# Adaptive-norm layer stack with gated feed-forwards, window pooling and gated linear recurrence

A Trainium2 kernel in raw Bass, and a series of changes to it. Each change is traced through the code, then its result is given.

Each engine runs a hardware loop over `DEPTH` layers, and semaphores with per-layer thresholds order the engines. Weights pass through three slots: the scalar engine writes `w_hi`, the vector engine writes the remainder `w_lo`, and the tensor engine waits on `lo_split` before using a unit. Nine modulation vectors per layer are formed in PSUM banks 6 and 7, copied to `part`, transposed by `ada_turn`, and added to their bias by `finish_vector` (for `SC1`, its second half only). The vector engine orders its own dependent steps with `Own`, whose count per layer must equal `VECTOR_STEPS`. After the loop the last normalised rows are scaled, transposed, copied out of PSUM and stored.

## The inputs

The reference program's inputs, by name, type and shape:

~~~text
x_prompt: float32 [1, 256, 1024]
x_sample: float32 [8, 1, 1024]
state_pool: float32 [2, 8, 15, 512]
state_conv: float32 [2, 8, 3, 512]
state_rglru: float32 [2, 8, 512]
c_prompt: float32 [1, 1024]
c_sample: float32 [8, 1024]
w_ada: float32 [2, 1024, 9216]
b_ada: float32 [2, 9216]
ffn1_wgu: float32 [2, 1024, 5376]
ffn1_wdown: float32 [2, 2688, 1024]
w_in: float32 [2, 1024, 1536]
w_out: float32 [2, 1024, 1024]
w_pool: float32 [2, 4, 128, 128]
pool_scale: float32 [2, 512]
conv_w: float32 [2, 4, 512]
conv_b: float32 [2, 512]
w_rg_a: float32 [2, 8, 64, 64]
b_rg_a: float32 [2, 512]
w_rg_x: float32 [2, 8, 64, 64]
b_rg_x: float32 [2, 512]
lru_lambda: float32 [2, 512]
ffn2_wgu: float32 [2, 1024, 5376]
ffn2_wdown: float32 [2, 2688, 1024]
ln_g: float32 [2, 3, 1024]
ln_b: float32 [2, 3, 1024]
~~~

## The kernel

This version passes the check below. Parts that the changes do not touch are left out, as marked.

~~~python
from contextlib import ExitStack
import concourse.bass as bass
from concourse import mybir
from concourse.alu_op_type import AluOpType as ALU
ACT = mybir.ActivationFunctionType
F32 = mybir.dt.float32
F32R = mybir.dt.float32r
AX_X = mybir.AxisListType.X
P = 128
SLOTS = 3
ADA_SLOTS = 4
WINDOWS = (2, 4, 8, 16)
VECTOR_STEPS = 176
class Own:
    def __init__(self, eng, sem):
        self.eng, self.sem, self.base, self.n = eng, sem, 0, 0
    def did(self, ins):
        ins.then_inc(self.sem, 1)
        self.n += 1
    def wait(self):
        self.eng.wait_ge(self.sem, self.base + self.n)
    def then(self, ins):
        self.did(ins)
        self.wait()
def trunk(nc: bass.Bass, x_prompt, x_sample, state_pool, state_conv, state_rglru, c_prompt, c_sample,
# ... lines 26 to 28 left out
    DEPTH, D, _ = w_in.shape
    TP = x_prompt.shape[1]
    B = x_sample.shape[0]
    T = TP + B
    DT = D // P
    FT = ffn1_wdown.shape[1] // P
    WT = pool_scale.shape[1] // P
    BUF = state_pool.shape[2]
    CW = conv_w.shape[1]
    NMOD = w_ada.shape[2] // D
    HD = w_rg_a.shape[2]
    C = 1 + B
    ALPHA = (2 * DEPTH) ** 0.25
    EPS = 1e-5 / ALPHA ** 2
    LRU_C = 8.0
    assert (TP, DT, FT, WT, CW, HD, BUF) == (256, 8, 21, 4, 4, 64, 15)
    UP_UNITS, DOWN_UNITS, IN_UNITS, OUT_UNITS = FT, 12, 6, 6
    UNITS = 2 * (UP_UNITS + DOWN_UNITS) + IN_UNITS + OUT_UNITS
    UP = (0, UP_UNITS + DOWN_UNITS + IN_UNITS + OUT_UNITS)
    DOWN = (UP[0] + UP_UNITS, UP[1] + UP_UNITS)
    IN = DOWN[0] + DOWN_UNITS
    OUT = IN + IN_UNITS
    ROUNDS = UNITS // SLOTS
    assert UNITS % SLOTS == 0
    OUT_PLAN = [(0, 2, 0), (2, 3, 0), (5, 3, 0), (5, 3, 1), (2, 3, 1), (0, 2, 1)]
    S1, SC1, G1, S2, SC2, G2, S3, SC3, G3 = range(NMOD)
    CHUNKS = 4
    HALVES = 2
    PIECES = 4
    N_PARAM = 17
    with ExitStack() as ctx:
        def sb(name, shape, dt=F32, c=ctx):
            return c.enter_context(nc.sbuf_tensor(name, shape, dt))
        def sem(name):
            return ctx.enter_context(nc.semaphore(name))
# ... lines 64 to 121 left out
        wg = sb("wg", [P, 2, WT, P])
        bank = [ctx.enter_context(nc.psum_tensor(f"bank{i}", [P, 512], F32)) for i in range(8)]
        ADA_PART = (6, 7)
        ADA_OUT = [(6, 6)] * NMOD
        ADA_OUT[S1], ADA_OUT[SC1] = (3, 3), (6, 5)
        MEAN, VAR = 4, 5
        GATE_BANKS = (4, 5, 0, 1, 4, 5, 0, 1)
        bias_mod = pT[:, 0:NMOD * DT].rearrange("p (v m) -> p v m", v=NMOD)
        ln_gT = pT[:, NMOD * DT:NMOD * DT + 3 * DT].rearrange("p (v m) -> p v m", v=3)
        ln_bT = pT[:, NMOD * DT + 3 * DT:NMOD * DT + 6 * DT].rearrange("p (v m) -> p v m", v=3)
        pscT, cbT, baT, bxT, lamT = (qT[:, WT * i:WT * (i + 1)] for i in (0, 5, 6, 7, 8))
        cwT = qT[:, WT:5 * WT].rearrange("p (k m) -> p k m", k=CW)
        c8, nc8 = sp[:, 0], sp[:, 1]
# ... lines 135 to 206 left out
        def _(sync):
            with sync.Fori(0, DEPTH) as l:
# ... lines 209 to 222 left out
                def load_ada(v, chunks=range(CHUNKS)):
                    for c in chunks:
                        sync.wait_ge(ada_used, l * (NMOD * CHUNKS) + (v * CHUNKS + c + 1))
                        sync.dma_start(ada_raw[:, c], ada_view[l, v, c // 2, c % 2]).then_inc(ada_landed[c], 16)
                def load_gate_ups(f, first, end=UP_UNITS // SLOTS):
                    with sync.Fori(first, end) as r:
                        for j in range(SLOTS):
                            load_gate_up(f, r * SLOTS + j, r * SLOTS + (UP[f] + j), j)
                def load_downs(f, first=0, end=DOWN_UNITS // SLOTS):
                    with sync.Fori(first, end) as pair:
                        for third in range(3):
                            load_down(f, pair, third, pair * SLOTS + (DOWN[f] + third))
# ... lines 235 to 262 left out
                load_ada(SC3, (2, 3))
                for j in range(SLOTS):
                    load_gate_up(1, j, UP[1] + j, j)
                load_ada(G3)
                load_gate_ups(1, 1)
                load_downs(1)
            y_view = y_prompt.rearrange("o (a p) d -> p (o a) d", p=P)
            for a in (0, D // 2):
                sync.wait_ge(fin_read, 2 * ((a + D // 2) // P))
                sync.dma_start(y_view[:, :, a:a + D // 2], x_rows[:, :, a:a + D // 2]).then_inc(y_stored, 16)
            sync.dma_start(y_sample.rearrange("b o d -> (b o) d"), ys_rows[:]).then_inc(y_stored, 16)
            sync.wait_ge(y_stored, 48)
        @block.gpsimd
        def _(pool):
            pool.memset(ident[:], 0.0).then_inc(consts, 1)
            pool.memset(mean_w[:], 1.0 / D).then_inc(consts, 1)
            pool.memset(cT[:], 0.0).then_inc(consts, 1)
            pool.memset(eps[:], EPS).then_inc(consts, 1)
# ... lines 281 to 293 left out
            with pool.Fori(0, DEPTH) as l:
                def load(dst, src):
                    pool.dma_start(dst, src).then_inc(param_landed, 16)
                lw = lambda a: a[l].rearrange("(r c) -> r c", c=P)
                nb, nl = NMOD * DT, 3 * DT
# ... lines 299 to 309 left out
                for k, a in enumerate((w_rg_a, w_rg_x)):
                    for e in range(2):
                        heads = a[l].rearrange("(m e) i j -> e i m j", e=2)[e]
                        load(wg[HD * e:HD * (e + 1), k, :, HD * e:HD * (e + 1)], heads)
                pool.dma_start(pool_sample[l, :, 0:BUF - 1], state_pool[l, :, 1:BUF]).then_inc(stored, 16)
                pool.dma_start(conv_sample[l, :, 0:CW - 2], state_conv[l, :, 1:CW - 1]).then_inc(stored, 16)
                for i, (g, b) in enumerate(((last_ln[:, 0], last_ln[:, 1]), (ln_gT[:, 0], ln_bT[:, 0]),
                                            (ln_gT[:, 1], ln_bT[:, 1]))):
# ... lines 318 to 334 left out
        def _(pe):
            def transpose_rows(out, rows):
                return pe.transpose(out, rows, ident[0:rows.shape[0], 0:rows.shape[0]])
# ... lines 338 to 352 left out
            def layer(l):
                def unit_ready(unit):
                    pe.wait_ge(lo_split, l * UNITS + unit + (1 + SLOTS))
# ... lines 356 to 362 left out
                def weight(slot, i):
                    return w_hi[:, slot, i * P:(i + 1) * P], w_lo[:, slot, i * P:(i + 1) * P]
                def ada_part(v, h):
                    if h == 0 and v != SC1:
                        pe.wait_ge(mod_read, l * NMOD + (v + 1))
                    pe.wait_ge(part_ready, l * (NMOD * HALVES) + (v * HALVES + h + 1))
                    for k in range(DT):
                        c = 2 * h + k // 4
                        if k % 4 == 0:
                            pe.wait_ge(ada_landed[c], (l * NMOD + (v + 1)) * 16)
                        for g in range(4):
                            mm = pe.matmul(bank[ADA_PART[h]][32 * g:32 * g + 32, 0:P], cT[:, k, :],
                                           ada_raw[:, c, k % 4, g * P:(g + 1) * P], start=k == 0, stop=k == DT - 1,
                                           tile_position=(0, 32 * g))
                        if k % 4 == 3:
                            mm.then_inc(ada_used, 1)
                def ada_turn(v, h):
                    pe.wait_ge(part_ready, l * (NMOD * HALVES) + (v * HALVES + h + 3))
                    mm = pe.transpose(bank[ADA_OUT[v][h]][:, (h + 1) * P:(h + 2) * P], part[:, h], ident[:])
                    if h:
                        mm.then_inc(mod_out, 1)
                    elif v == SC1:
                        mm.then_inc(half_out, 1)
                def ada_rest(v):
                    ada_part(v, 1)
                    ada_turn(v, 0)
                    ada_turn(v, 1)
                def ada(v):
                    ada_part(v, 0)
                    ada_rest(v)
                def mean(i):
                    pe.wait_ge(sums_ready, l * 3 + (i + 1))
                    pe.matmul(bank[MEAN][:, 0:T], mean_w[:], zsum[:], start=True, stop=True).then_inc(stat_out, 1)
                def variance(i):
                    for m in range(DT):
                        if m % 2 == 0:
                            pe.wait_ge(squared, l * (3 * DT // 2) + (i * DT // 2 + m // 2 + 1))
                        mm = pe.matmul(bank[VAR][:, 0:T], mean_w[:], sq[:, m], start=m == 0, stop=m == DT - 1)
                    mm.then_inc(stat_out, 1)
                def norm_beside(i, v, after):
                    ada_part(v, 0)
                    mean(i)
                    ada_rest(v)
                    variance(i)
                    ada_part(after, 0)
                    if i == 0:
                        ada_part(after, 1)
                def keep_warm(n):
                    for _ in range(n):
                        pe.matmul(bank[ADA_PART[1]][:, 0:P], ident[:], ident[:], start=True, stop=True)
                def inputs_ready(first, k):
                    pe.wait_ge(m_ready, l * (3 * DT + 2) + (first + k + 1))
                def down_pair(f, pair, gate):
                    for third in range(3):
                        unit_ready(DOWN[f] + 3 * pair + third)
                        pe.wait_ge(h_ready, l * (2 * FT) + (f * FT + 7 * (third + 1) + 1))
                        if third == 0:
                            pe.wait_ge(up_read, l * (2 * FT) + (f * FT + FT - 2 + min(pair, 1) + 3))
                            pe.wait_ge(pair_read, l * 8 + (f * 4 + pair + 1))
                        for i in range(2):
                            for k in range(7):
                                mm = product(bank[2 * (pair % 2) + i][:, 0:T], *weight(third, 2 * k + i),
                                             h_hi[:, 7 * third + k], h_lo[:, 7 * third + k],
                                             third == 0 and k == 0, third == 2 and k == 6)
                        mm.then_inc(units_done, 1)
                        if pair == 0 and third == 0:
                            ada_turn(gate, 0)
                            ada_turn(gate, 1)
                def feed_forward(f, vectors):
                    with pe.Fori(0, UP_UNITS // SLOTS) as r:
                        for j in range(SLOTS):
                            if j == 0 and f == 0:
                                pe.wait_ge(prep_read, l * 2 + 2)
                            if j == 1 and f == 1:
                                pe.wait_ge(rows_ready, l * 3 + 3)
                            unit_ready(r * SLOTS + (UP[f] + j))
                            turn = l * (2 * FT) + r * SLOTS + (f * FT + j + 1)
                            pe.wait_ge(gate_read, turn)
                            if j == 0:
                                pe.wait_ge(up_read, turn)
                                for k in range(DT):
                                    inputs_ready(f * (2 * DT + 2), k)
                                    product(bank[2 * j][:, 0:T], *weight(j, k), m_hi[:, k], m_lo[:, k],
                                            k == 0, k == DT - 1, gate_done)
                                    product(bank[2 * j + 1][:, 0:T], *weight(j, DT + k), m_hi[:, k], m_lo[:, k],
                                            k == 0, k == DT - 1, units_done)
                                continue
                            for k in range(DT):
                                product(bank[2 * j][:, 0:T], *weight(j, k), m_hi[:, k], m_lo[:, k],
                                        k == 0, k == DT - 1, gate_done)
                            pe.wait_ge(up_read, turn)
                            for k in range(DT):
                                product(bank[2 * j + 1][:, 0:T], *weight(j, DT + k), m_hi[:, k], m_lo[:, k],
                                        k == 0, k == DT - 1, units_done)
                    if f == 0:
                        ada_part(vectors[0], 0)
                    ada_part(vectors[0], 1)
                    for pair in range(4):
                        down_pair(f, pair, vectors[0])
                        if pair == 1 and len(vectors) > 1:
                            ada(vectors[1])
                ada(S1)
                ada_part(SC1, 0)
# ... lines 466 to 477 left out
                def recurrence_gates():
                    pe.wait_ge(xc_ready, l + 1)
                    pe.wait_ge(in_read, l * 4 + 4)
                    for i, b in enumerate(GATE_BANKS):
                        if i >= 4:
                            pe.wait_ge(sig_done, l * (2 * WT) + i - 3)
                        pe.matmul(bank[b][:, 0:T], wg[:, i // WT, i % WT, :], xc[:, i % WT, :],
                                  start=True, stop=True).then_inc(gate_mm, 1)
                for u in range(IN_UNITS):
                    if u == 1:
                        ada_turn(G2, 0)
                        ada_turn(G2, 1)
                    if u == 5:
                        recurrence_gates()
                        pe.wait_ge(sig_done, l * (2 * WT) + 6)
                    unit_ready(IN + u)
                    if u == 3:
                        pe.wait_ge(in_read, l * 4 + 1)
                    steps = [(i, k) for i in range(2) for k in range(DT)]
                    if u == 0:
# ... lines 498 to 505 left out
                pe.wait_ge(sig_done, (l + 1) * (2 * WT))
                for g in range(WT):
                    if g == 2:
                        pe.wait_ge(gates_read, l * 2 + 1)
                    pe.matmul(bank[g][:, 0:T], wp[:, g, :], z[:, g, :], start=True, stop=True)\
                      .then_inc(pool_mm, 1)
                ada(S3)
                pe.wait_ge(ypool_done, l * WT + WT)
                pe.wait_ge(gates_read, l * 2 + 2)
                for i, (m0, n, kh) in enumerate(OUT_PLAN):
                    unit_ready(OUT + i)
                    if i == 2:
                        pe.wait_ge(mod_read, l * NMOD + (S3 + 2))
                    if i % 3 == 0:
                        inputs_ready(2 * DT, kh)
                    for m in range(n):
                        for k in range(4):
                            mm = product(bank[m0 + m][:, 0:T], *weight(i % SLOTS, k * n + m),
                                         m_hi[:, 4 * kh + k], m_lo[:, 4 * kh + k],
                                         kh == 0 and k == 0, kh == 1 and k == 3)
                    mm.then_inc(units_done, 1)
                def turn_rows():
                    for b, src, a, n in ((2, up, TP, BUF + B), (3, ul, TP, CW - 1 + B), (4, hs, TP - 1, 1 + B)):
                        for m in range(WT):
                            t = pe.transpose(bank[b][0:n, m * P:(m + 1) * P], src[:, m, a:a + n], ident[:])
                        t.then_inc(rows_out, 1)
                pe.wait_ge(out_read, l * 3 + 1)
                norm_beside(1, SC3, G3)
                turn_rows()
                feed_forward(1, [G3])
                keep_warm(8)
                mean(2)
                keep_warm(6)
                variance(2)
            with pe.Fori(0, DEPTH) as l:
                layer(l)
            for m in range(DT):
                pe.wait_ge(final_x, m + 1)
                b = bank[m]
                for a in range(TP // P):
                    pe.transpose(b[:, a * P:(a + 1) * P], x[:, m, a * P:(a + 1) * P], ident[:])
                pe.transpose(b[0:B, TP:TP + P], x[:, m, TP:T], ident[:]).then_inc(fin_out, 1)
        @block.scalar
        def _(act):
            act.dma_start(c_rows[0:1, :], c_prompt).then_inc(c_landed, 16)
            act.dma_start(c_rows[1:C, :], c_sample).then_inc(c_landed, 16)
            act.dma_start(xs_rows[:], x_sample.rearrange("b o d -> (b o) d")).then_inc(x_landed, 16)
            act.dma_start(x_rows[:], x_prompt.rearrange("o (a p) d -> p (o a) d", p=P)).then_inc(x_landed, 16)
            act.wait_ge(c_landed, 32)
            act.activation(c_rows[:], c_rows[:], ACT.Silu).then_inc(c_silu, 1)
            def layer(l):
                def split(unit, rounds, slot):
                    act.wait_ge(w_landed[slot], (l * ROUNDS + rounds + 1) * 32)
                    act.wait_ge(units_done, l * UNITS + unit + 1)
                    act.activation(w_hi[:, slot], raw[:, slot], ACT.Copy).then_inc(hi_split, 1)
                def split_at(unit):
                    split(unit, unit // SLOTS, unit % SLOTS)
                def ada_copy(v, halves=(0, 1)):
                    for h in halves:
                        act.wait_ge(ada_used, l * (NMOD * CHUNKS) + (v * CHUNKS + 2 * h + 2 + ADA_SLOTS))
                        act.activation(part[:, h], bank[ADA_PART[h]][:, 0:P], ACT.Copy).then_inc(part_ready, 1)
                def norm(i, v):
                    act.activation(spare[:], eps[:], ACT.Sqrt)
                    if v is not None:
                        ada_copy(v, (0,))
                    for g in range(DT // 2):
                        act.wait_ge(centred, l * (3 * DT // 2) + (i * DT // 2 + g + 1))
                        act.activation(sq[:, 2 * g:2 * g + 2], z[:, 2 * g:2 * g + 2], ACT.Square).then_inc(squared, 1)
                    if v is not None:
                        ada_copy(v, (1,))
                    act.wait_ge(stat_out, l * 6 + (2 * i + 2))
                    act.activation(rstd[:], bank[VAR][:, 0:T], ACT.Sqrt, bias=eps[:]).then_inc(std_ready, 1)
                def modulate(i, piece, m0=0, n=DT):
                    def full(m):
                        act.wait_ge(normed, l * (3 * DT) + (i * DT + m + 1))
                        act.activation(sq[:, m, 0:TP], z[:, m, 0:TP], ACT.Identity, scale=coef[:, 0, m, 0:1],
                                       bias=coef[:, 1, m, 0:1]).then_inc(m_full, 1)
                    def high(m):
                        act.wait_ge(m_full, l * (3 * DT) + (i * DT + m + 1))
                        act.activation(m_hi[:, m], sq[:, m], ACT.Copy).then_inc(m_hi_done, 1)
                    act.wait_ge(coef_ready, l * PIECES + (piece + 1))
                    full(m0)
                    act.wait_ge(sample_full, l * PIECES + (piece + 1))
                    high(m0)
                    full(m0 + 1)
                    for m in range(m0 + 2, m0 + n):
                        full(m)
                        high(m - 1)
                    high(m0 + n - 1)
                def feed_forward(f, vectors):
                    with act.Fori(0, UP_UNITS // SLOTS) as r:
                        for j in range(SLOTS):
                            n = UP[f] + j + 2
                            split(r * SLOTS + n, r + n // SLOTS, n % SLOTS)
                            turn = l * (2 * FT) + r * SLOTS + (f * FT + j + 1)
                            act.wait_ge(gate_done, turn)
                            act.activation(gate_act[:], bank[2 * j][:, 0:T], ACT.Silu).then_inc(gate_read, 1)
                            act.wait_ge(up_read, turn + 3)
                            act.activation(h_hi[:, r * SLOTS + j], h_full[:], ACT.Copy).then_inc(h_hi_done, 1)
                    ada_copy(vectors[0])
                    for i in range(DOWN_UNITS - (2 if f else 0)):
                        split_at(DOWN[f] + i + 2)
                        if i == 1 and f == 0:
                            act.wait_ge(lam_ready, l + 1)
                            act.activation(sp[:, 4], sp[:, 3], ACT.Exp).then_inc(lam_exp, 1)
                        if i == 5 and len(vectors) > 1:
                            ada_copy(vectors[1])
# ... lines 613 to 617 left out
                modulate(0, 1, 4, 4)
                split_at(1)
                feed_forward(0, [G1, S2])
                norm(0, SC2)
                modulate(1, 2)
                for i in range(IN_UNITS):
                    if i == 1:
                        ada_copy(G2)
                    if i < 5:
                        split_at(IN + i + 2)
                    if i >= 4:
                        act.wait_ge(x_ready, l * (3 * DT) + 2 * DT)
                        act.wait_ge(units_done, l * UNITS + IN + i + 1 + SLOTS)
# ... lines 631 to 634 left out
                    if i == 4:
                        for n, gb in enumerate(GATE_BANKS):
# ... lines 637 to 639 left out
                            act.activation(dst[:, m], bank[gb][:, 0:T], ACT.Sigmoid,
                                           bias=b[:, m:m + 1]).then_inc(sig_done, 1)
                        act.wait_ge(sig_done, (l + 1) * (2 * WT))
                        for m in range(WT):
# ... lines 644 to 655 left out
                ada_copy(S3, (0,))
                act.wait_ge(ratio_ready, l + 1)
                act.activation(rg[:], tt[:], ACT.Sqrt).then_inc(root_done, 1)
                ada_copy(S3, (1,))
                act.wait_ge(gates_read, l * 2 + 2)
                act.activation(z[:, WT:], z[:, WT:], ACT.Gelu_apprx_tanh).then_inc(gelu_done, 1)
                split_at(OUT + 2)
                act.wait_ge(ylru_done, l + 1)
                act.activation(m_hi[:, WT:], z[:, WT:], ACT.Copy).then_inc(m_hi_done, 1)
                for i in range(1, OUT_UNITS):
                    split_at(OUT + i + 2)
                norm(1, SC3)
                modulate(2, 3)
                feed_forward(1, [G3])
                norm(2, None)
            with act.Fori(0, DEPTH) as l:
                layer(l)
            for m in range(DT):
                act.wait_ge(normed, DEPTH * (3 * DT) + m + 1)
                act.activation(x[:, m], z[:, m], ACT.Identity, scale=ln_gT[:, 2, m:m + 1],
                               bias=ln_bT[:, 2, m:m + 1]).then_inc(final_x, 1)
        @block.vector
        def _(dve):
            own = Own(dve, vector_steps)
            n_consts = 6 + WT + sum(w - 1 for w in WINDOWS)
            dve.wait_ge(consts, n_consts)
            own.did(dve.memset(last_ln[:, 0], 1.0))
# ... lines 683 to 686 left out
            for m in range(DT):
                dve.wait_ge(init_out, 2 + m)
                dve.tensor_copy(z[:, m], bank[1 + m % 4][:, 0:T]).then_inc(normed, 1)
            prologue = own.n
            def layer(l):
                own.base, own.n = l * VECTOR_STEPS + prologue, 0
                def split(unit, slot):
                    dve.wait_ge(hi_split, l * UNITS + unit + 1)
                    dve.tensor_tensor(w_lo[:, slot], raw[:, slot], w_hi[:, slot].bitcast(F32), ALU.subtract)\
                       .then_inc(lo_split, 1)
                def half_turned(v, h):
                    return bank[ADA_OUT[v][h]][:, (h + 1) * P:(h + 2) * P]\
                        .rearrange("p (m c) -> p m c", c=32)[:, :, 0:C]
                def bias(v, m0, n):
                    return bias_mod[:, v, m0:m0 + n].unsqueeze(2).broadcast_to([P, n, C])
                def finish_vector(v):
                    dve.wait_ge(mod_out, l * NMOD + (v + 1))
                    if v == SC1:
                        dve.tensor_tensor(mod[:, v, 4:8], half_turned(v, 1), bias(v, 4, 4), ALU.add).then_inc(mod_read, 1)
                    else:
                        both = bank[ADA_OUT[v][0]][:, P:3 * P].rearrange("p (m c) -> p m c", c=32)[:, :, 0:C]
                        dve.tensor_tensor(mod[:, v], both, bias(v, 0, DT), ALU.add).then_inc(mod_read, 1)
                    if v in (G1, G2, G3):
                        factor = (1.0 if v == G2 else 0.5) / ALPHA
                        dve.wait_ge(mod_read, l * NMOD + (v + 2))
                        own.did(dve.tensor_scalar(mod[:, v], mod[:, v], factor, factor, ALU.mult, ALU.add))
                def coefficients(shift, scale, g, b, m0=0, n=DT):
                    own.wait()
                    t = slice(m0, m0 + n)
                    g, b = (a[:, t].unsqueeze(2).broadcast_to([P, n, C]) for a in (g, b))
                    own.then(dve.tensor_tensor(coef[:, 1, t], mod[:, scale, t], b, ALU.mult))
                    own.did(dve.tensor_tensor(coef[:, 1, t], coef[:, 1, t], mod[:, shift, t], ALU.add))
                    dve.tensor_tensor(coef[:, 0, t], mod[:, scale, t], g, ALU.mult).then_inc(coef_ready, 1)
                def modulate_samples(piece, m0=0, n=DT):
                    t = slice(m0, m0 + n)
                    dve.wait_ge(coef_ready, l * PIECES + (piece + 1))
                    own.then(dve.tensor_tensor(sq[:, t, TP:T], z[:, t, TP:T], coef[:, 0, t, 1:C], ALU.mult))
                    dve.tensor_tensor(sq[:, t, TP:T], sq[:, t, TP:T], coef[:, 1, t, 1:C], ALU.add)\
                       .then_inc(sample_full, 1)
                def split_input(i, m0=0, n=DT):
                    for m in range(m0, m0 + n):
                        dve.wait_ge(m_hi_done, l * (3 * DT + 2) + (m + 1 + (0, DT, 2 * DT + 2)[i]))
                        dve.tensor_tensor(m_lo[:, m], sq[:, m], m_hi[:, m].bitcast(F32), ALU.subtract)\
                           .then_inc(m_ready, 1)
                def residual(tiles, gate, read, first, last):
                    own.wait()
                    for m, b in tiles:
                        dve.wait_ge(x_ready, l * (3 * DT) + ({G1: 0, G2: DT, G3: 2 * DT}[gate] + m + 1))
                        own.did(dve.scalar_tensor_tensor(z[:, m, 0:TP], bank[b][:, 0:TP], mod[:, gate, m, 0:1],
                                                         x[:, m, 0:TP], ALU.mult, ALU.add))
# ... lines 737 to 744 left out
                    for m, _ in tiles:
# ... lines 746 to 749 left out
                        else:
                            dve.tensor_tensor(zsum[:], zsum[:], z[:, m], ALU.add).then_inc(sums_ready, 1)
                def norm(i, shift=None, scale=None, units=()):
                    dve.wait_ge(stat_out, l * 6 + (2 * i + 1))
                    for g in range(DT // 2):
                        a = 2 * g
                        dve.tensor_tensor(z[:, a:a + 2], z[:, a:a + 2],
                                          bank[MEAN][:, 0:T].unsqueeze(1).broadcast_to([P, 2, T]),
                                          ALU.subtract).then_inc(centred, 1)
                    for unit in units:
                        split(unit, unit % SLOTS)
                    if scale is not None:
                        finish_vector(scale)
                        dve.wait_ge(mod_read, l * NMOD + (scale + 2))
                        coefficients(shift, scale, ln_gT[:, i], ln_bT[:, i])
                    dve.wait_ge(centred, (l * 3 + (i + 1)) * (DT // 2))
                    dve.wait_ge(std_ready, l * 3 + (i + 1))
                    own.did(dve.reciprocal(rstd[:], rstd[:]))
                    own.wait()
                    for m in range(DT):
                        o = dve.tensor_tensor(z[:, m, 0:TP], z[:, m, 0:TP], rstd[:, 0:TP], ALU.mult)
                        if m == 0:
                            own.did(o)
                            dve.tensor_tensor(z[:, :, TP:T], z[:, :, TP:T],
                                              rstd[:, TP:T].unsqueeze(1).broadcast_to([P, DT, B]), ALU.mult)\
                               .then_inc(normed, 1)
                            if scale is not None:
                                dve.wait_ge(normed, l * (3 * DT) + ((i + 1) * DT + 1))
                                modulate_samples(i + 2)
                        else:
                            o.then_inc(normed, 1)
                def negative_lambda():
                    own.did(dve.tensor_scalar(sp[:, 2], lamT, -1.0, None, ALU.mult))
                    own.wait()
                    dve.tensor_tensor(sp[:, 3], sp[:, 2], lamT, ALU.min).then_inc(lam_ready, 1)
                    dve.wait_ge(lam_ready, l + 1)
                def softplus():
# ... lines 787 to 800 left out
                def feed_forward(f, gate, between):
                    with dve.Fori(0, UP_UNITS // SLOTS) as r:
                        for j in range(SLOTS):
                            n = UP[f] + j + 2
                            split(r * SLOTS + n, n % SLOTS)
                            turn = l * (2 * FT) + r * SLOTS + (f * FT + j + 1)
                            dve.wait_ge(units_done, l * UNITS + r * SLOTS + (UP[f] + j + 1 + SLOTS))
                            dve.wait_ge(gate_read, turn + 3)
                            dve.wait_ge(h_ready, turn)
                            dve.tensor_tensor(h_full[:], gate_act[:], bank[2 * j + 1][:, 0:T], ALU.mult)\
                               .then_inc(up_read, 1)
                            dve.wait_ge(h_hi_done, turn)
                            dve.tensor_tensor(h_lo[:, r * SLOTS + j], h_full[:],
                                              h_hi[:, r * SLOTS + j].bitcast(F32), ALU.subtract)\
                               .then_inc(h_ready, 1)
                    for i in range(DOWN_UNITS):
                        n = DOWN[f] + i + 2
                        if n < UNITS and i < DOWN_UNITS - 1:
                            split(n, n % SLOTS)
                        if i == 0 and f == 0:
                            negative_lambda()
                        if i == 1:
                            finish_vector(between[0])
                        if i == 3 and f == 0:
                            softplus()
                        if i == 5 and len(between) > 1:
                            finish_vector(between[1])
                        if i % 3 == 2:
                            pair = i // 3
                            dve.wait_ge(units_done, l * UNITS + (DOWN[f] + i + 1 + SLOTS))
                            residual([(2 * pair + i, 2 * (pair % 2) + i) for i in range(2)], gate,
                                     (pair_read, l * 8 + (f * 4 + pair + 1 + 2)), 0, DT - 1)
                split(0, 0)
                dve.wait_ge(prep_out, l + 1)
                own.did(dve.tensor_copy(pT[:], bank[1][:, 128:248]))
                own.wait()
                scales = bias_mod[:, SC1::SC2 - SC1]
                own.did(dve.tensor_scalar(scales, scales, 1.0, None, ALU.add))
# ... lines 839 to 867 left out
                split(1, 1)
                feed_forward(0, G1, [G1, S2])
                norm(0, S2, SC2, [IN + 1])
                split_input(1)
                own.did(dve.memset(up[:, :, 0:BUF], 0.0))
                own.did(dve.memset(ul[:, :, 0:CW - 1], 0.0))
                def convolve():
                    for m in range(WT):
                        own.did(dve.tensor_scalar(xc[:, m, 0:TP], ul[:, m, 0:TP], cwT[:, 0, m:m + 1], cbT[:, m:m + 1],
                                                  ALU.mult, ALU.add))
                    own.did(dve.tensor_copy(uls[:, :, :, CW - 1], ul[:, :, CW - 1 + TP:]))
                    own.wait()
                    for k in range(1, CW):
                        for m in range(WT):
                            own.did(dve.scalar_tensor_tensor(xc[:, m, 0:TP], ul[:, m, k:k + TP], cwT[:, k, m:m + 1],
                                                             xc[:, m, 0:TP], ALU.mult, ALU.add))
                        own.wait()
                    taps = cwT.rearrange("p k m -> p m k").unsqueeze(2).broadcast_to([P, WT, B, CW])
                    own.then(dve.tensor_tensor(prod[:], uls[:], taps, ALU.mult))
                    own.then(dve.tensor_reduce(small[:], prod[:], AX_X, ALU.add))
                    dve.tensor_tensor(xc[:, :, TP:T], small[:], cbT.unsqueeze(2).broadcast_to([P, WT, B]), ALU.add)\
                       .then_inc(xc_ready, 1)
                def window_sums():
                    own.wait()
                    dve.wait_ge(in_read, l * 4 + 2)
                    own.then(dve.tensor_tensor(win_a[:, :, 1:TP + BUF], up[:, :, 1:TP + BUF], up[:, :, 0:TP + BUF - 1],
                                               ALU.add))
                    for g, (dst, src) in ((1, (win_b, win_a)), (2, (win_a, win_b)), (3, (win_b, win_a))):
                        w = WINDOWS[g]
                        own.then(dve.tensor_tensor(dst[:, g:WT, w - 1:TP + BUF], src[:, g:WT, w - 1:TP + BUF],
                                                   src[:, g:WT, w // 2 - 1:TP + BUF - w // 2], ALU.add))
                def windows():
                    dve.wait_ge(x_ready, l * (3 * DT) + 2 * DT)
                    own.wait()
                    own.did(dve.tensor_copy(us[:, :, :, BUF], up[:, :, BUF + TP:]))
                    for g, w in enumerate(WINDOWS):
                        own.did(dve.scalar_tensor_tensor(z[:, g, 0:TP], (win_a, win_b)[g % 2][:, g, BUF:BUF + TP], 1.0 / w,
                                                         up[:, g, BUF:BUF + TP], ALU.mult, ALU.subtract))
                    own.wait()
                    for g, w in enumerate(WINDOWS):
                        own.did(dve.tensor_tensor(z[:, g, 0:16], (win_a, win_b)[g % 2][:, g, BUF:BUF + 16],
                                                  inv_head[:, g], ALU.mult))
                        own.did(dve.tensor_reduce(small[:, g], us[:, g, :, BUF + 1 - w:BUF + 1], AX_X, ALU.add))
                    own.wait()
                    own.did(dve.tensor_tensor(z[:, 0:WT, 0:16], z[:, 0:WT, 0:16], up[:, :, BUF:BUF + 16], ALU.subtract))
                    for g, w in enumerate(WINDOWS):
# ... lines 914 to 916 left out
                            own.did(o)
                    o.then_inc(pooled_ready, 1)
                for i in range(4):
                    split(IN + i + 2, (IN + i + 2) % SLOTS)
                    if i == 2:
                        window_sums()
                    dve.wait_ge(units_done, l * UNITS + (IN + i + 1 + SLOTS))
                    dst, pad = ((up, BUF), (ul, CW - 1))[i // 2]
                    m = 2 * (i % 2)
                    own.did(dve.tensor_copy(dst[:, m, pad:pad + T], bank[2 * (i % 3)][:, 0:T]))
                    dve.tensor_copy(dst[:, m + 1, pad:pad + T], bank[2 * (i % 3) + 1][:, 0:T])\
                       .then_inc(in_read, 1)
                dve.wait_ge(in_read, l * 4 + 4)
                convolve()
                finish_vector(G2)
                split(OUT, OUT % SLOTS)
                windows()
                dve.wait_ge(sig_done, (l + 1) * (2 * WT))
                own.did(dve.tensor_tensor(ig[:], ig[:], xc[:], ALU.mult))
                dve.wait_ge(decay_done, (l + 1) * (2 * WT))
                own.then(dve.tensor_tensor(rg[:], av[:], av[:], ALU.mult))
                dve.scalar_tensor_tensor(tt[:], rg[:], 1.0, tt[:], ALU.add, ALU.mult).then_inc(ratio_ready, 1)
                own.did(dve.tensor_tensor(hs[:, :, TP:T], av[:, :, TP:T], h0[:], ALU.mult))
                dve.wait_ge(m_hi_done, l * (3 * DT + 2) + (2 * DT + 1))
# ... lines 941 to 947 left out
                                                   ALU.mult, ALU.add))
                own.then(dve.tensor_tensor(hs[:, :, TP:T], hs[:, :, TP:T], ig[:, :, TP:T], ALU.add))
                own.wait()
                finish_vector(S3)
                dve.wait_ge(gelu_done, l + 1)
                dve.tensor_tensor(z[:, WT:], z[:, WT:], hs[:], ALU.mult).then_inc(ylru_done, 1)
                split(OUT + 2, (OUT + 2) % SLOTS)
                dve.wait_ge(m_hi_done, l * (3 * DT + 2) + (2 * DT + 2))
                dve.tensor_tensor(m_lo[:, WT:], z[:, WT:], m_hi[:, WT:].bitcast(F32), ALU.subtract)\
                   .then_inc(m_ready, 1)
                for i, (m0, n, kh) in enumerate(OUT_PLAN):
                    if 0 < i < OUT_UNITS - 2:
                        split(OUT + i + 2, (OUT + i + 2) % SLOTS)
                    if kh:
                        dve.wait_ge(units_done, l * UNITS + (OUT + i + 1 + SLOTS))
                        residual([(m, m) for m in range(m0, m0 + n)], G2, (out_read, l * 3 + (i - 2)), 5, 1)
                def turn_rows():
                    for i, (b, n) in enumerate(((2, BUF + B), (3, CW - 1 + B), (4, 1 + B))):
                        dve.wait_ge(rows_out, l * 3 + i + 1)
                        dve.tensor_copy(s_rows[32 * i:32 * i + n, :], bank[b][0:n, :]).then_inc(rows_ready, 1)
                norm(1, S3, SC3, [UP[1], UP[1] + 1])
                split_input(2)
                turn_rows()
                feed_forward(1, G3, [G3])
                norm(2)
                assert own.n == VECTOR_STEPS, own.n
            with dve.Fori(0, DEPTH) as l:
                layer(l)
            for m in range(DT):
                dve.wait_ge(fin_out, m + 1)
                dve.tensor_copy(ys_rows[:, m * P:(m + 1) * P], bank[m][0:B, TP:TP + P]).then_inc(fin_read, 1)
                dve.tensor_copy(x_rows[:, :, m * P:(m + 1) * P],
                                bank[m][:, 0:TP].rearrange("p (a d) -> p a d", a=2)).then_inc(fin_read, 1)
_INS = ['x_prompt', 'x_sample', 'state_pool', 'state_conv', 'state_rglru', 'c_prompt', 'c_sample', 'w_ada', 'b_ada',
        'ffn1_wgu', 'ffn1_wdown', 'w_in', 'w_out', 'w_pool', 'pool_scale', 'conv_w', 'conv_b', 'w_rg_a', 'b_rg_a',
        'w_rg_x', 'b_rg_x', 'lru_lambda', 'ffn2_wgu', 'ffn2_wdown', 'ln_g', 'ln_b']
def kernel(**inputs):
    import numpy as _np
    import concourse.bacc as _bacc
# ... lines 987 to 995 left out
    for name in _INS:
        a = _np.ascontiguousarray(inputs[name])
        arrays[f"in_{name}_dram"] = a
        args.append(nc.dram_tensor(f"in_{name}_dram", a.shape, _mybir.dt.from_np(a.dtype), kind="ExternalInput").ap())
    for i, shape in enumerate(outs):
        args.append(nc.dram_tensor(f"out_{i}_dram", shape, _mybir.dt.float32, kind="ExternalOutput").ap())
# ... lines 1002 to 1005 left out
~~~

## The check

Each version is built for the chip and then run in the instruction-level simulator with its race detector on. The run must end, and the outputs must be finite and agree with the reference within bounds. A version can fail by a data race (a PSUM bank conflict among them), a semaphore race, a deadlock, NaN or inf, wrong values, a read of memory that it has not written, or a refusal by the build. The simulator fills memory that was never written with NaN and refuses most reads of bytes that still belong to an earlier tile.

## Change 1, to the kernel above

~~~diff
--- before.py
+++ after.py
@@ -766,18 +766,12 @@
                     dve.wait_ge(std_ready, l * 3 + (i + 1))
                     own.did(dve.reciprocal(rstd[:], rstd[:]))
                     own.wait()
+                    own.then(dve.tensor_tensor(z[:, :, TP:T], z[:, :, TP:T],
+                                               rstd[:, TP:T].unsqueeze(1).broadcast_to([P, DT, B]), ALU.mult))
                     for m in range(DT):
-                        o = dve.tensor_tensor(z[:, m, 0:TP], z[:, m, 0:TP], rstd[:, 0:TP], ALU.mult)
-                        if m == 0:
-                            own.did(o)
-                            dve.tensor_tensor(z[:, :, TP:T], z[:, :, TP:T],
-                                              rstd[:, TP:T].unsqueeze(1).broadcast_to([P, DT, B]), ALU.mult)\
-                               .then_inc(normed, 1)
-                            if scale is not None:
-                                dve.wait_ge(normed, l * (3 * DT) + ((i + 1) * DT + 1))
-                                modulate_samples(i + 2)
-                        else:
-                            o.then_inc(normed, 1)
+                        dve.tensor_tensor(z[:, m, 0:TP], z[:, m, 0:TP], rstd[:, 0:TP], ALU.mult).then_inc(normed, 1)
+                        if m == 1 and scale is not None:
+                            modulate_samples(i + 2)
                 def negative_lambda():
                     own.did(dve.tensor_scalar(sp[:, 2], lamT, -1.0, None, ALU.mult))
                     own.wait()
~~~

The change moves the `rstd` scaling of the sample columns of `z` ahead of the loop over `m` in `norm`, orders it by `own.then`, and calls `modulate_samples` after tile 1. Two things are to be checked: whether every reader of `z[:, :, TP:T]` is ordered after that scaling, and whether the counts of `own` and `normed` per layer match what their waits and `VECTOR_STEPS` expect.

`own.then` calls `did` and then `wait`, so the vector engine issues nothing further until the scaling of `z[:, :, TP:T]` has completed. `modulate_samples(i + 2)` is issued behind that wait, so its read of `z[:, t, TP:T]` finds scaled columns; `coef_ready` still guards `coef`. Other engines learn of a tile through `normed`, as in `act.wait_ge(normed, DEPTH * (3 * DT) + m + 1)`. All eight increments of a `norm` now sit on products issued behind `own.then`, so any of them implies finished sample columns.

Formerly the tile 0 product counted in `own` and the sample product carried the first `normed` increment; the two have exchanged roles. From the reciprocal on, `own` counts that step, the sample product and, with a `scale`, the one `own.then` of `modulate_samples`: three, or two in `norm(2)`, as before, so `VECTOR_STEPS` stays 176. `normed` gains 8 per `norm` and 24, or `3 * DT`, per layer, with tile `m` giving increment `m + 1`. `sample_full` follows tile 1 without a wait on the scalar engine, so `high(m0)` is served.

Verdict: it passes the check.

Result: the version passed the check.

## Change 2, to the kernel above

~~~diff
--- before.py
+++ after.py
@@ -125,6 +125,7 @@
         ADA_OUT = [(6, 6)] * NMOD
         ADA_OUT[S1], ADA_OUT[SC1] = (3, 3), (6, 5)
         MEAN, VAR = 4, 5
+        FIN_BANKS = 8
         GATE_BANKS = (4, 5, 0, 1, 4, 5, 0, 1)
         bias_mod = pT[:, 0:NMOD * DT].rearrange("p (v m) -> p v m", v=NMOD)
         ln_gT = pT[:, NMOD * DT:NMOD * DT + 3 * DT].rearrange("p (v m) -> p v m", v=3)
@@ -266,12 +267,11 @@
                 load_ada(G3)
                 load_gate_ups(1, 1)
                 load_downs(1)
-            y_view = y_prompt.rearrange("o (a p) d -> p (o a) d", p=P)
-            for a in (0, D // 2):
-                sync.wait_ge(fin_read, 2 * ((a + D // 2) // P))
-                sync.dma_start(y_view[:, :, a:a + D // 2], x_rows[:, :, a:a + D // 2]).then_inc(y_stored, 16)
+            sync.wait_ge(fin_read, DT)
+            y_rows = z[:].rearrange("p m t -> p (m t)")[:, 0:2 * D].rearrange("p (a d) -> p a d", a=2)
+            sync.dma_start(y_prompt.rearrange("o (a p) d -> p (o a) d", p=P), y_rows).then_inc(y_stored, 16)
             sync.dma_start(y_sample.rearrange("b o d -> (b o) d"), ys_rows[:]).then_inc(y_stored, 16)
-            sync.wait_ge(y_stored, 48)
+            sync.wait_ge(y_stored, 32)
         @block.gpsimd
         def _(pool):
             pool.memset(ident[:], 0.0).then_inc(consts, 1)
@@ -541,7 +541,9 @@
                 layer(l)
             for m in range(DT):
                 pe.wait_ge(final_x, m + 1)
-                b = bank[m]
+                b = bank[m % FIN_BANKS]
+                if m >= FIN_BANKS:
+                    pe.wait_ge(fin_read, m - FIN_BANKS + 1)
                 for a in range(TP // P):
                     pe.transpose(b[:, a * P:(a + 1) * P], x[:, m, a * P:(a + 1) * P], ident[:])
                 pe.transpose(b[0:B, TP:TP + P], x[:, m, TP:T], ident[:]).then_inc(fin_out, 1)
@@ -973,11 +975,12 @@
                 assert own.n == VECTOR_STEPS, own.n
             with dve.Fori(0, DEPTH) as l:
                 layer(l)
+            y_rows = z[:].rearrange("p m t -> p (m t)")[:, 0:2 * D].rearrange("p (a d) -> p a d", a=2)
+            dve.wait_ge(final_x, DT)
             for m in range(DT):
                 dve.wait_ge(fin_out, m + 1)
-                dve.tensor_copy(ys_rows[:, m * P:(m + 1) * P], bank[m][0:B, TP:TP + P]).then_inc(fin_read, 1)
-                dve.tensor_copy(x_rows[:, :, m * P:(m + 1) * P],
-                                bank[m][:, 0:TP].rearrange("p (a d) -> p a d", a=2)).then_inc(fin_read, 1)
+                dve.tensor_copy(y_rows[:, :, m * P:(m + 1) * P], bank[m % FIN_BANKS][:, 0:TP].rearrange("p (a d) -> p a d", a=2))
+                dve.tensor_copy(ys_rows[:, m * P:(m + 1) * P], bank[m % FIN_BANKS][0:B, TP:TP + P]).then_inc(fin_read, 1)
 _INS = ['x_prompt', 'x_sample', 'state_pool', 'state_conv', 'state_rglru', 'c_prompt', 'c_sample', 'w_ada', 'b_ada',
         'ffn1_wgu', 'ffn1_wdown', 'w_in', 'w_out', 'w_pool', 'pool_scale', 'conv_w', 'conv_b', 'w_rg_a', 'b_rg_a',
         'w_rg_x', 'b_rg_x', 'lru_lambda', 'ffn2_wgu', 'ffn2_wdown', 'ln_g', 'ln_b']
~~~

The change gathers the final prompt rows in a view of `z` in place of `x_rows`, stores them with one DMA, and increments `fin_read` once per tile. Two things are to be checked: whether all reads of `z` have ended before `y_rows` overwrites it, and whether `fin_read` at `DT` covers both copies of every tile before the stores read them.

In `norm(2)` the vector engine scales `z` and increments `normed` for each tile. The scalar engine's closing loop waits `DEPTH * (3 * DT) + m + 1`, reads `z[:, m]` into `x[:, m]` and increments `final_x`. The vector engine now passes `dve.wait_ge(final_x, DT)` before its first copy into `y_rows`, so all eight reads, and the `normed` writes they waited for, have ended. The closing transposes read `x`, so reusing `z` does not touch their input. The view takes `2 * D` = 2048 columns, and `z` holds 8 tiles of more than 256, so it fits.

For each `m` the vector engine waits `fin_out` at `m + 1`, copies into `y_rows`, then copies into `ys_rows` with the single `fin_read` increment. The Trainium skill's PSUM page calls the VectorE queue strict FIFO, so that increment stands behind both copies, and `DT` = 8 means sixteen copies done. Both stores are issued behind `sync.wait_ge(fin_read, DT)`, and two stores add 32 to `y_stored`. `FIN_BANKS` is 8, so no bank is reused and `m >= FIN_BANKS` never holds.

Verdict: it passes the check.

Result: the version passed the check.

## Change 3, to the kernel above

This one passes the check and is taken as given; later changes start from it.

~~~diff
--- before.py
+++ after.py
@@ -399,14 +399,20 @@
                             pe.wait_ge(squared, l * (3 * DT // 2) + (i * DT // 2 + m // 2 + 1))
                         mm = pe.matmul(bank[VAR][:, 0:T], mean_w[:], sq[:, m], start=m == 0, stop=m == DT - 1)
                     mm.then_inc(stat_out, 1)
+                def turn_rows():
+                    for b, src, a, n in ((2, up, TP, BUF + B), (3, ul, TP, CW - 1 + B), (4, hs, TP - 1, 1 + B)):
+                        for m in range(WT):
+                            t = pe.transpose(bank[b][0:n, m * P:(m + 1) * P], src[:, m, a:a + n], ident[:])
+                        t.then_inc(rows_out, 1)
                 def norm_beside(i, v, after):
                     ada_part(v, 0)
                     mean(i)
                     ada_rest(v)
                     variance(i)
                     ada_part(after, 0)
-                    if i == 0:
-                        ada_part(after, 1)
+                    if i == 1:
+                        turn_rows()
+                    ada_part(after, 1)
                 def keep_warm(n):
                     for _ in range(n):
                         pe.matmul(bank[ADA_PART[1]][:, 0:P], ident[:], ident[:], start=True, stop=True)
@@ -456,7 +462,7 @@
                                         k == 0, k == DT - 1, units_done)
                     if f == 0:
                         ada_part(vectors[0], 0)
-                    ada_part(vectors[0], 1)
+                        ada_part(vectors[0], 1)
                     for pair in range(4):
                         down_pair(f, pair, vectors[0])
                         if pair == 1 and len(vectors) > 1:
@@ -509,11 +515,15 @@
                         pe.wait_ge(gates_read, l * 2 + 1)
                     pe.matmul(bank[g][:, 0:T], wp[:, g, :], z[:, g, :], start=True, stop=True)\
                       .then_inc(pool_mm, 1)
-                ada(S3)
+                ada_part(S3, 0)
+                ada_part(S3, 1)
                 pe.wait_ge(ypool_done, l * WT + WT)
                 pe.wait_ge(gates_read, l * 2 + 2)
                 for i, (m0, n, kh) in enumerate(OUT_PLAN):
                     unit_ready(OUT + i)
+                    if i == 1:
+                        ada_turn(S3, 0)
+                        ada_turn(S3, 1)
                     if i == 2:
                         pe.wait_ge(mod_read, l * NMOD + (S3 + 2))
                     if i % 3 == 0:
@@ -524,14 +534,8 @@
                                          m_hi[:, 4 * kh + k], m_lo[:, 4 * kh + k],
                                          kh == 0 and k == 0, kh == 1 and k == 3)
                     mm.then_inc(units_done, 1)
-                def turn_rows():
-                    for b, src, a, n in ((2, up, TP, BUF + B), (3, ul, TP, CW - 1 + B), (4, hs, TP - 1, 1 + B)):
-                        for m in range(WT):
-                            t = pe.transpose(bank[b][0:n, m * P:(m + 1) * P], src[:, m, a:a + n], ident[:])
-                        t.then_inc(rows_out, 1)
                 pe.wait_ge(out_read, l * 3 + 1)
                 norm_beside(1, SC3, G3)
-                turn_rows()
                 feed_forward(1, [G3])
                 keep_warm(8)
                 mean(2)
@@ -871,17 +875,17 @@
                 split_input(1)
                 own.did(dve.memset(up[:, :, 0:BUF], 0.0))
                 own.did(dve.memset(ul[:, :, 0:CW - 1], 0.0))
-                def convolve():
-                    for m in range(WT):
-                        own.did(dve.tensor_scalar(xc[:, m, 0:TP], ul[:, m, 0:TP], cwT[:, 0, m:m + 1], cbT[:, m:m + 1],
-                                                  ALU.mult, ALU.add))
-                    own.did(dve.tensor_copy(uls[:, :, :, CW - 1], ul[:, :, CW - 1 + TP:]))
+                def convolve(tiles):
+                    for m in tiles:
+                        own.did(dve.tensor_scalar(xc[:, m, 0:TP], ul[:, m, 0:TP], cwT[:, 0, m:m + 1],
+                                                  cbT[:, m:m + 1], ALU.mult, ALU.add))
                     own.wait()
                     for k in range(1, CW):
-                        for m in range(WT):
+                        for m in tiles:
                             own.did(dve.scalar_tensor_tensor(xc[:, m, 0:TP], ul[:, m, k:k + TP], cwT[:, k, m:m + 1],
                                                              xc[:, m, 0:TP], ALU.mult, ALU.add))
                         own.wait()
+                def convolve_samples():
                     taps = cwT.rearrange("p k m -> p m k").unsqueeze(2).broadcast_to([P, WT, B, CW])
                     own.then(dve.tensor_tensor(prod[:], uls[:], taps, ALU.mult))
                     own.then(dve.tensor_reduce(small[:], prod[:], AX_X, ALU.add))
@@ -920,14 +924,21 @@
                     split(IN + i + 2, (IN + i + 2) % SLOTS)
                     if i == 2:
                         window_sums()
+                    if i == 3:
+                        own.wait()
+                        dve.wait_ge(in_read, l * 4 + 3)
+                        convolve((0, 1))
                     dve.wait_ge(units_done, l * UNITS + (IN + i + 1 + SLOTS))
                     dst, pad = ((up, BUF), (ul, CW - 1))[i // 2]
                     m = 2 * (i % 2)
                     own.did(dve.tensor_copy(dst[:, m, pad:pad + T], bank[2 * (i % 3)][:, 0:T]))
                     dve.tensor_copy(dst[:, m + 1, pad:pad + T], bank[2 * (i % 3) + 1][:, 0:T])\
                        .then_inc(in_read, 1)
+                own.wait()
                 dve.wait_ge(in_read, l * 4 + 4)
-                convolve()
+                own.did(dve.tensor_copy(uls[:, :, :, CW - 1], ul[:, :, CW - 1 + TP:]))
+                convolve((2, 3))
+                convolve_samples()
                 finish_vector(G2)
                 split(OUT, OUT % SLOTS)
                 windows()
~~~

## Change 4, on top of change 3

~~~diff
--- before.py
+++ after.py
@@ -521,9 +521,6 @@
                 pe.wait_ge(gates_read, l * 2 + 2)
                 for i, (m0, n, kh) in enumerate(OUT_PLAN):
                     unit_ready(OUT + i)
-                    if i == 1:
-                        ada_turn(S3, 0)
-                        ada_turn(S3, 1)
                     if i == 2:
                         pe.wait_ge(mod_read, l * NMOD + (S3 + 2))
                     if i % 3 == 0:
@@ -534,12 +531,16 @@
                                          m_hi[:, 4 * kh + k], m_lo[:, 4 * kh + k],
                                          kh == 0 and k == 0, kh == 1 and k == 3)
                     mm.then_inc(units_done, 1)
+                def turn_rows():
+                    for b, src, a, n in ((2, up, TP, BUF + B), (3, ul, TP, CW - 1 + B), (4, hs, TP - 1, 1 + B)):
+                        for m in range(WT):
+                            t = pe.transpose(bank[b][0:n, m * P:(m + 1) * P], src[:, m, a:a + n], ident[:])
+                        t.then_inc(rows_out, 1)
                 pe.wait_ge(out_read, l * 3 + 1)
                 norm_beside(1, SC3, G3)
+                turn_rows()
                 feed_forward(1, [G3])
-                keep_warm(8)
                 mean(2)
-                keep_warm(6)
                 variance(2)
             with pe.Fori(0, DEPTH) as l:
                 layer(l)
~~~

The change removes the two `ada_turn(S3, ...)` calls from the `OUT_PLAN` loop, defines `turn_rows` after that loop and calls it after `norm_beside`, and drops the `keep_warm` calls. Two things are to be checked: whether `rows_out` advances by the three per layer that its waits count, and whether `mod_out` receives the increment for `S3` that `finish_vector(S3)` awaits.

`turn_rows` increments `rows_out` once for each of its three sources. In the version it starts from, `norm_beside` already calls it when `i == 1`, and that call stays. The second call makes six increments per layer, against vector waits of `l * 3 + i + 1`, and rewrites banks 2, 3 and 4 with no wait for the copies that read them. That is a fault, but it lies behind the `OUT_PLAN` loop.

`mod_out` gains one per vector, from `ada_turn(v, 1)`. In layer 0 the vectors `S1` to `G2` bring it to 6, and `finish_vector(S3)` waits for `S3 + 1` = 7. `ada_part(S3, 0)` and `ada_part(S3, 1)` never touch `mod_out`; the next turn on the tensor engine is that of `SC3`, inside `norm_beside(1, SC3, G3)`, after the loop.

At `i == 2` the tensor engine stands at `unit_ready(OUT + 2)`, which needs `split(OUT + 2, (OUT + 2) % SLOTS)`. The vector engine issues that split only after `finish_vector(S3)`. So the vector engine waits for a turn beyond the loop, the tensor engine cannot leave the loop without the split, and both stop in layer 0.

Verdict: it deadlocks.

Result: the version deadlocked.

~~~text
DeadlockException: Deadlock detected!
simulate(): machine quiescent with 9 timeline(s) still parked — deadlock:
  Core 0: DVE waits for PE, PE waits for DVE.
  The program has branches, so an instruction said to be still to come may never run.
  Core 0: DVE is stuck at I-6002 (TensorTensor, kernel.py:713): mod_out (Sem127) is 6 and must be >= 7. PE I-1400 (Matmult, kernel.py:381) adds 1 on each pass of its loop, and PE is stuck in that loop at I-3182; 7 more instructions would add to it.
  Core 0: PE is stuck at I-3182 (RegisterAlu, just before kernel.py:357): lo_split (Sem113) is 44 and must be >= 45. DVE I-5280 (TensorTensor, kernel.py:700) adds 1 on each pass of its loop, and DVE is stuck in that loop at I-6002; 41 more instructions would add to it.
[cut]
~~~
